# When the delta-net decay matrices and row broadcasts are built, relative to the staggered gate computation

A Trainium2 kernel in Tile, reviewed for correctness before it was run.

## The reference

~~~python
import math
import jax, jax.numpy as jnp
from jax import lax
import numpy as np
D_MODEL = 2048
BATCH = 1
SEQ = 512
DEPTH = 1
ML_HEADS = 8
ML_QK_DIM = D_MODEL // 2 // ML_HEADS
ML_V_DIM = D_MODEL // ML_HEADS
ML_QK_WIDTH = ML_HEADS * ML_QK_DIM
ML_WIDTH = ML_HEADS * ML_V_DIM
GATE_SOFTCAP = 15.0
DN_HEADS = 16
DN_HEAD_DIM = D_MODEL // DN_HEADS
DN_WIDTH = DN_HEADS * DN_HEAD_DIM
CONV_WIDTH = 4
CHUNK = 64
NORM_EPS = 1e-6
IN_SIZES = (ML_QK_WIDTH, ML_QK_WIDTH, ML_WIDTH, ML_WIDTH, ML_WIDTH, ML_HEADS, ML_HEADS,
            3 * DN_WIDTH, DN_WIDTH, DN_HEADS, DN_HEADS,
            D_MODEL, D_MODEL)
IN_DIM = sum(IN_SIZES)
OUT_DIM = ML_WIDTH + DN_WIDTH
kernel_name = "hybrid_mlstm_gdn_gated_merge"
def _rmsnorm(x, w=None):
    xf = x.astype(jnp.float32)
    y = xf * lax.rsqrt(jnp.mean(xf * xf, axis=-1, keepdims=True) + NORM_EPS)
    return y if w is None else y * w.astype(jnp.float32)
def _l2norm(x):
    return x * lax.rsqrt(jnp.sum(x * x, axis=-1, keepdims=True) + NORM_EPS)
def _heads(t, n):
    b, s, _ = t.shape
    return t.reshape(b, s, n, -1).transpose(0, 2, 1, 3)
def _merge_heads(t):
    b, h, s, d = t.shape
    return t.transpose(0, 2, 1, 3).reshape(b, s, h * d)
def _chunks(t):
    b, h, s = t.shape[:3]
    t = t.reshape(b, h, s // CHUNK, CHUNK, *t.shape[3:])
    return jnp.moveaxis(t, 2, 0)
def _unchunk(t):
    nc, b, h, l, d = t.shape
    return jnp.moveaxis(t, 0, 2).reshape(b, h, nc * l, d)
def _softcap(t):
    return GATE_SOFTCAP * jnp.tanh(t / GATE_SOFTCAP)
def _mlstm_chunkwise(q, k, v, i_pre, logf):
    b_, h_, s_, dk = q.shape
    dv = v.shape[-1]
    q = q * (dk ** -0.5)
    qc, kc, vc = _chunks(q), _chunks(k), _chunks(v)
    ic, fc = _chunks(i_pre), _chunks(logf)
    bcum = jnp.cumsum(fc, axis=-1)
    causal = jnp.tril(jnp.ones((CHUNK, CHUNK), dtype=bool))
    dmat = bcum[..., :, None] - bcum[..., None, :] + ic[..., None, :]
    dmat = jnp.where(causal, dmat, -jnp.inf)
    dmax = jnp.max(dmat, axis=-1)
    scores = jnp.einsum('cbhtd,cbhsd->cbhts', qc, kc)
    w_end = bcum[..., -1:] - bcum + ic
    w_end_max = jnp.max(w_end, axis=-1)
    def step(carry, inp):
        C, n, m = carry
        q_c, k_c, v_c, b_c, dm_c, dmax_c, sc_c, we_c, wem_c = inp
        inter_log = b_c + m[..., None]
        m_t = jnp.maximum(inter_log, dmax_c)
        inter_w = jnp.exp(inter_log - m_t)
        intra_w = jnp.exp(dm_c - m_t[..., None]) * sc_c
        num = (inter_w[..., None] * jnp.einsum('bhtd,bhde->bhte', q_c, C)
               + jnp.einsum('bhts,bhse->bhte', intra_w, v_c))
        den = inter_w * jnp.einsum('bhtd,bhd->bht', q_c, n) + jnp.sum(intra_w, axis=-1)
        h = num / jnp.maximum(jnp.abs(den), jnp.exp(-m_t))[..., None]
        m_new = jnp.maximum(b_c[..., -1] + m, wem_c)
        decay = jnp.exp(b_c[..., -1] + m - m_new)
        kw = k_c * jnp.exp(we_c - m_new[..., None])[..., None]
        C_new = decay[..., None, None] * C + jnp.einsum('bhsd,bhse->bhde', kw, v_c)
        n_new = decay[..., None] * n + jnp.sum(kw, axis=-2)
        return (C_new, n_new, m_new), h
    init = (jnp.zeros((b_, h_, dk, dv), jnp.float32),
            jnp.zeros((b_, h_, dk), jnp.float32),
            jnp.zeros((b_, h_), jnp.float32))
    _, hs = lax.scan(step, init, (qc, kc, vc, bcum, dmat, dmax, scores, w_end, w_end_max))
    return _unchunk(hs)
def _gated_delta_chunkwise(q, k, v, beta, g):
    b_, h_, s_, dk = q.shape
    dv = v.shape[-1]
    q = q * (dk ** -0.5)
    qc, kc, vc = _chunks(q), _chunks(k), _chunks(v)
    bc, gc = _chunks(beta), _chunks(g)
    gam = jnp.cumsum(gc, axis=-1)
    incl = jnp.tril(jnp.ones((CHUNK, CHUNK), dtype=bool))
    strict = jnp.tril(jnp.ones((CHUNK, CHUNK), dtype=bool), k=-1)
    rel = gam[..., :, None] - gam[..., None, :]
    decay_mat = jnp.where(incl, jnp.exp(jnp.where(incl, rel, 0.0)), 0.0)
    kk = jnp.einsum('cbhtd,cbhsd->cbhts', kc, kc)
    a_mat = jnp.where(strict, bc[..., :, None] * kk * decay_mat, 0.0)
    lhs = a_mat + jnp.eye(CHUNK, dtype=a_mat.dtype)
    rhs = jnp.concatenate([vc * bc[..., None], kc * (bc * jnp.exp(gam))[..., None]], axis=-1)
    sol = lax.linalg.triangular_solve(lhs, rhs, left_side=True, lower=True, unit_diagonal=True)
    w_val, w_k = sol[..., :dv], sol[..., dv:]
    qk = jnp.einsum('cbhtd,cbhsd->cbhts', qc, kc) * decay_mat
    q_dec = qc * jnp.exp(gam)[..., None]
    k_end = kc * jnp.exp(gam[..., -1:] - gam)[..., None]
    g_end = jnp.exp(gam[..., -1])
    def step(S, inp):
        wv, wk, qk_c, qd, ke, ge = inp
        u = wv - jnp.einsum('bhtd,bhde->bhte', wk, S)
        o = jnp.einsum('bhtd,bhde->bhte', qd, S) + jnp.einsum('bhts,bhse->bhte', qk_c, u)
        S_new = ge[..., None, None] * S + jnp.einsum('bhsd,bhse->bhde', ke, u)
        return S_new, o
    S0 = jnp.zeros((b_, h_, dk, dv), jnp.float32)
    _, os_ = lax.scan(step, S0, (w_val, w_k, qk, q_dec, k_end, g_end))
    return _unchunk(os_)
def _causal_conv_silu(x, w):
    kw = w.shape[0]
    s = x.shape[1]
    xp = jnp.pad(x, ((0, 0), (kw - 1, 0), (0, 0)))
    y = sum(w[j].astype(jnp.float32) * xp[:, j:j + s] for j in range(kw))
    return jax.nn.silu(y)
def _hybrid_layer(h, norm_w, w_in, ml_i_bias, ml_f_bias, ml_norm_w,
                  dn_conv_w, dn_a_log, dn_dt_bias, dn_norm_w, w_out):
    u = _rmsnorm(h, norm_w)
    proj = jnp.matmul(u, w_in.astype(jnp.float32))
    idx = np.cumsum(IN_SIZES)[:-1].tolist()
    (ml_q, ml_k, ml_v, ml_o, ml_z, ml_i, ml_f,
     dn_qkv, dn_z, dn_b, dn_a, gate_a, gate_b) = jnp.split(proj, idx, axis=-1)
    i_pre = _softcap(ml_i + ml_i_bias).transpose(0, 2, 1)
    logf = jax.nn.log_sigmoid(_softcap(ml_f + ml_f_bias)).transpose(0, 2, 1)
    h_a = _mlstm_chunkwise(_heads(ml_q, ML_HEADS), _heads(ml_k, ML_HEADS),
                           _heads(ml_v, ML_HEADS), i_pre, logf)
    h_a = _merge_heads(_rmsnorm(h_a)) * ml_norm_w.astype(jnp.float32)
    h_a = h_a * jax.nn.sigmoid(ml_o) * jax.nn.silu(ml_z)
    qkv = _causal_conv_silu(dn_qkv, dn_conv_w)
    dq, dk_, dv_ = jnp.split(qkv, 3, axis=-1)
    dq = _l2norm(_heads(dq, DN_HEADS))
    dk_ = _l2norm(_heads(dk_, DN_HEADS))
    dv_ = _heads(dv_, DN_HEADS)
    beta = jax.nn.sigmoid(dn_b).transpose(0, 2, 1)
    g = (-jnp.exp(dn_a_log.astype(jnp.float32))
         * jax.nn.softplus(dn_a + dn_dt_bias)).transpose(0, 2, 1)
    h_b = _gated_delta_chunkwise(dq, dk_, dv_, beta, g)
    h_b = _rmsnorm(h_b, dn_norm_w)
    h_b = _merge_heads(h_b) * jax.nn.silu(dn_z)
    w_out = w_out.astype(jnp.float32)
    y_a = jnp.matmul(h_a, w_out[:ML_WIDTH])
    y_b = jnp.matmul(h_b, w_out[ML_WIDTH:])
    return jax.nn.sigmoid(gate_a) * y_a + jax.nn.sigmoid(gate_b) * y_b
def setup_inputs(seed: int = 0) -> dict:
    key = jax.random.key(seed)
    ks = jax.random.split(key, 13)
    x = jax.random.normal(ks[0], (BATCH, SEQ, D_MODEL), jnp.float32)
    norm_w = 1.0 + 0.05 * jax.random.normal(ks[1], (DEPTH, D_MODEL), jnp.float32)
    w_in = jax.random.normal(ks[2], (DEPTH, D_MODEL, IN_DIM), jnp.float32) * D_MODEL ** -0.5
    ml_i_bias = 0.1 * jax.random.normal(ks[3], (DEPTH, ML_HEADS), jnp.float32)
    ml_f_bias = 3.0 + 0.5 * jax.random.normal(ks[4], (DEPTH, ML_HEADS), jnp.float32)
    ml_norm_w = 1.0 + 0.05 * jax.random.normal(ks[5], (DEPTH, ML_WIDTH), jnp.float32)
    dn_conv_w = jax.random.normal(ks[6], (DEPTH, CONV_WIDTH, 3 * DN_WIDTH), jnp.float32) * CONV_WIDTH ** -0.5
    dn_a_log = jnp.log(jax.random.uniform(ks[7], (DEPTH, DN_HEADS), jnp.float32, 1.0, 16.0))
    dt = jnp.exp(jax.random.uniform(ks[8], (DEPTH, DN_HEADS), jnp.float32,
                                    math.log(1e-3), math.log(1e-1)))
    dn_dt_bias = dt + jnp.log(-jnp.expm1(-dt))
    dn_norm_w = 1.0 + 0.05 * jax.random.normal(ks[9], (DEPTH, DN_HEAD_DIM), jnp.float32)
    w_out = jax.random.normal(ks[10], (DEPTH, OUT_DIM, D_MODEL), jnp.float32) * OUT_DIM ** -0.5
    final_norm_w = 1.0 + 0.05 * jax.random.normal(ks[11], (D_MODEL,), jnp.float32)
    return {"x": x, "norm_w": norm_w, "w_in": w_in, "ml_i_bias": ml_i_bias,
            "ml_f_bias": ml_f_bias, "ml_norm_w": ml_norm_w, "dn_conv_w": dn_conv_w,
            "dn_a_log": dn_a_log, "dn_dt_bias": dn_dt_bias, "dn_norm_w": dn_norm_w,
            "w_out": w_out, "final_norm_w": final_norm_w}
def reference(x, norm_w, w_in, ml_i_bias, ml_f_bias, ml_norm_w, dn_conv_w,
              dn_a_log, dn_dt_bias, dn_norm_w, w_out, final_norm_w):
    h = x
    for l in range(DEPTH):
        y = _hybrid_layer(h, norm_w[l], w_in[l], ml_i_bias[l], ml_f_bias[l], ml_norm_w[l],
                          dn_conv_w[l], dn_a_log[l], dn_dt_bias[l], dn_norm_w[l], w_out[l])
        h = h + y.astype(h.dtype)
    return _rmsnorm(h, final_norm_w).astype(x.dtype)
_drawn_inputs = setup_inputs
def setup_inputs(seed=0):
    import zlib
    import numpy as np
    out = dict(_drawn_inputs(seed))
    spreads = {}
    factors = {'ml_i_bias': 64.0, 'ml_norm_w': 8.0, 'dn_norm_w': 4.613}
    for name, (base, spread) in spreads.items():
        noise = np.random.default_rng([zlib.crc32(name.encode()), seed]).standard_normal(out[name].shape)
        drawn = base * np.exp(spread * noise) if base else spread * noise
        out[name] = __import__('jax').numpy.asarray(drawn.astype(out[name].dtype))
    for name, factor in factors.items():
        out[name] = (out[name] * factor).astype(out[name].dtype)
    return out
~~~

## The kernel before

This version read memory that it had not written, or went out of bounds:

~~~text
RuntimeError: Attempt to read data for sbuf tensor ngam_267 (id: 30) accessed memory that's uninitialized
~~~

~~~python
import math
from contextlib import ExitStack
import concourse.bass as bass
import concourse.tile as tile
from concourse import mybir
from concourse.masks import make_identity
from concourse._compat import with_exitstack
F32 = mybir.dt.float32
F32R = mybir.dt.float32r
AF = mybir.ActivationFunctionType
ALU = mybir.AluOpType
PSUM = mybir.MemoryType.PSUM if hasattr(mybir, "MemoryType") else bass.MemoryType.PSUM
DRAM = bass.MemoryType.DRAM
P = 128
S = 512
NC = S // P
D = 2048
KT = D // P
NB = 256
KP = 2
EPS = 1e-6
CAP = 15.0
MLH, DNH = 8, 16
ML_Q, ML_K, ML_V, ML_O, ML_Z = 0, 1024, 2048, 4096, 6144
ML_I = 8192
DN_Q, DN_K, DN_V, DN_Z = 8208, 10256, 12304, 14352
DN_B = 16400
GATE = 16432
BS = 32
NSYS = 32
UNITS = [("d", 0), ("d", 1), ("m", 0), ("d", 2), ("d", 3), ("m", 1),
         ("d", 4), ("d", 5), ("m", 2), ("d", 6), ("d", 7), ("m", 3)]
@with_exitstack
def hybrid_block(
    ctx: ExitStack,
    tc: tile.TileContext,
    x: bass.AP,
    norm_w: bass.AP,
    w_in: bass.AP,
    ml_i_bias: bass.AP,
    ml_f_bias: bass.AP,
    ml_norm_w: bass.AP,
    dn_conv_w: bass.AP,
    dn_a_log: bass.AP,
    dn_dt_bias: bass.AP,
    dn_norm_w: bass.AP,
    w_out: bass.AP,
    final_norm_w: bass.AP,
    out: bass.AP,
):
    nc = tc.nc
    ctx.enter_context(tc.manual_schedule(engines={mybir.EngineType.PE}))
    V, A, G, T = nc.vector, nc.scalar, nc.gpsimd, nc.tensor
    cp = ctx.enter_context(tc.tile_pool(name="cp", bufs=1))
    wp = ctx.enter_context(tc.tile_pool(name="wp", bufs=4))
    dr = ctx.enter_context(tc.tile_pool(name="dr", bufs=1, space=DRAM))
    rows_d = dr.tile([32, S], F32, tag="rows", name="rows_d")
    h_d = dr.tile([2 * KT, P, S], F32, tag="hd", name="h_d")
    tg_d = dr.tile([NC, P, 2 * D], F32, tag="tgd", name="tg_d")
    ident = cp.tile([P, P], F32, tag="ident", name="ident")
    make_identity(nc, ident)
    ones2 = cp.tile([P, 2], F32, tag="ones2", name="ones2")
    G.memset(ones2, 1.0)
    convc = cp.tile([P, 192], F32, tag="convc", name="convc")
    normc = cp.tile([P, 33], F32, tag="normc", name="normc")
    bia = cp.tile([P, 48], F32, tag="bia", name="bia")
    def load_params(tp, psp):
        nr = tp.tile([33, P], F32, tag="prow", name="nrow")
        nc.scalar.dma_start(nr[0:16, :], norm_w.rearrange("(a p) -> a p", p=P))
        nc.scalar.dma_start(nr[16:32, :], ml_norm_w.rearrange("(a p) -> a p", p=P))
        nc.scalar.dma_start(nr[32:33, :], dn_norm_w.rearrange("(a p) -> a p", p=P))
        cv = dn_conv_w.rearrange("j (a p) -> (j a) p", p=P)
        crs = []
        for i in range(2):
            cr = tp.tile([96, P], F32, tag="crow", name=f"crow{i}", bufs=2)
            nc.scalar.dma_start(cr, cv[i * 96:(i + 1) * 96, :])
            crs.append(cr)
        o = 0
        for ap, n in ((ml_i_bias, MLH), (ml_f_bias, MLH), (dn_a_log, DNH), (dn_dt_bias, DNH)):
            nc.scalar.dma_start(bia[:, o:o + n], ap.partition_broadcast(P))
            o += n
        pt = psp.tile([P, 512], F32, tag="wk", name="pprm")
        T.transpose(pt[:, 0:33], nr, ident[0:33, 0:33])
        for i in range(2):
            T.transpose(pt[:, 64 + 96 * i:160 + 96 * i], crs[i], ident[0:96, 0:96])
        V.tensor_copy(normc[:, 0:16], pt[:, 0:16])
        V.tensor_scalar(out=normc[:, 16:32], in0=pt[:, 16:32], scalar1=0.25, scalar2=None, op0=ALU.mult)
        V.tensor_scalar(out=normc[:, 32:33], in0=pt[:, 32:33], scalar1=0.5, scalar2=None, op0=ALU.mult)
        V.tensor_scalar(out=convc, in0=pt[:, 64:256], scalar1=0.5, scalar2=None, op0=ALU.mult)
    def split_hi(hi, src):
        A.copy(hi, src)
    def split_lo(lo, src, hi):
        V.tensor_tensor(out=lo, in0=src, in1=hi.bitcast(F32), op=ALU.subtract)
    def load_w(ap, nk, ncol):
        with tc.high_priority(offset=4000):
            raw = wp.tile([P, nk, ncol], F32, tag="wr", name="wr")
            hi = wp.tile([P, nk, ncol], F32R, tag="wh", name="wh")
            lo = wp.tile([P, nk, ncol], F32R, tag="wl", name="wl")
            nc.sync.dma_start(raw, ap.rearrange("(k p) n -> p k n", p=P))
            split_hi(hi, raw)
            split_lo(lo, raw, hi)
        return hi, lo
    def win_piece(kt0, col0):
        return load_w(w_in[kt0 * P:(kt0 + KP) * P, col0:col0 + NB], KP, NB)
    clock = {"t": 0}
    active = []
    def start(gen, wait=0):
        active.append([gen, clock["t"] + wait])
    def tick():
        clock["t"] += 1
        for r in list(active):
            if r[1] <= clock["t"]:
                try:
                    r[1] = clock["t"] + (next(r[0]) or 2)
                except StopIteration:
                    active.remove(r)
    ups = ExitStack()
    up = ups.enter_context(tc.tile_pool(name="up", bufs=1, side="right"))
    uh = up.tile([P, KT, S], F32R, tag="uh", name="uh")
    ul = up.tile([P, KT, S], F32R, tag="ul", name="ul")
    pss = ctx.enter_context(ExitStack())
    psj = pss.enter_context(tc.tile_pool(name="psj", bufs=3, space=PSUM))
    psw = pss.enter_context(tc.tile_pool(name="psw", bufs=3, space=PSUM))
    pso = pss.enter_context(tc.tile_pool(name="pso", bufs=2, space=PSUM))
    def proj_cm(col0, before=None):
        ps = [psj.tile([P, S], F32, tag="pj", name="pj") for _ in range(2)]
        for kt0 in range(0, KT, KP):
            hi, lo = win_piece(kt0, col0)
            if before is not None:
                before(kt0)
            for j in range(2):
                for k in range(KP):
                    kt = kt0 + k
                    wsl = slice(j * P, (j + 1) * P)
                    T.matmul(ps[j], hi[:, k, wsl], uh[:, kt, :], start=(kt == 0), stop=False)
                    T.matmul(ps[j], hi[:, k, wsl], ul[:, kt, :], start=False, stop=False)
                    T.matmul(ps[j], lo[:, k, wsl], uh[:, kt, :], start=False, stop=(kt == KT - 1))
                tick()
        return ps
    def proj_tm(col0):
        ps = [psj.tile([P, 2, NB], F32, tag="pj", name="pjt") for _ in range(2)]
        for kt0 in range(0, KT, KP):
            hi, lo = win_piece(kt0, col0)
            for c in range(NC):
                for k in range(KP):
                    kt = kt0 + k
                    o = ps[c // 2][:, c % 2, :]
                    tsl = slice(c * P, (c + 1) * P)
                    T.matmul(o, uh[:, kt, tsl], hi[:, k, :], start=(kt == 0 and c % 2 == 0), stop=False,
                             skip_group_check=True)
                    T.matmul(o, uh[:, kt, tsl], lo[:, k, :], start=False, stop=False, skip_group_check=True)
                    T.matmul(o, ul[:, kt, tsl], hi[:, k, :], start=False, stop=(kt == KT - 1),
                             skip_group_check=True)
                if c % 2:
                    tick()
        return ps
    p0s = ExitStack()
    p0 = p0s.enter_context(tc.tile_pool(name="p0", bufs=1))
    xts = []
    for c in range(NC):
        xt = p0.tile([P, D], F32, tag=f"x{c}", name=f"xt{c}")
        nc.sync.dma_start(xt, x[c * P:(c + 1) * P, :])
        xts.append(xt)
    load_params(p0, psw)
    ss = p0.tile([P, NC], F32, tag="ss", name="ss")
    rs = p0.tile([P, NC], F32, tag="rs", name="rs")
    mhalf = cp.tile([P, NC], F32, tag="mhalf", name="mhalf")
    G.memset(mhalf, -0.5)
    half = cp.tile([P, 2, NC], F32, tag="half", name="half")
    G.memset(half, 0.5)
    for c in range(NC):
        jk = p0.tile([P, D], F32, tag="jk", name="jk", bufs=1)
        A.activation(jk, xts[c], AF.Square, accum_out=ss[:, c:c + 1])
        V.tensor_scalar(out=rs[:, c:c + 1], in0=ss[:, c:c + 1], scalar1=1.0 / D, scalar2=EPS,
                        op0=ALU.mult, op1=ALU.add)
        G.tensor_tensor(out=rs[:, c:c + 1], in0=rs[:, c:c + 1], in1=mhalf[:, c:c + 1], op=ALU.pow)
        V.tensor_scalar(out=xts[c], in0=xts[c], scalar1=rs[:, c:c + 1], scalar2=None, op0=ALU.mult)
    def make_u(kt):
        pool, tg = ((psw, "wk"), (pso, "o"))[kt % 2]
        pt = pool.tile([P, S], F32, tag=tg, name="put")
        for c in range(NC):
            T.transpose(pt[:, c * P:(c + 1) * P], xts[c][:, kt * P:(kt + 1) * P], ident)
        A.activation(uh[:, kt, :], pt, AF.Copy, scale=normc[:, kt:kt + 1])
        V.scalar_tensor_tensor(out=ul[:, kt, :], in0=pt, scalar=normc[:, kt:kt + 1],
                               in1=uh[:, kt, :].bitcast(F32), op0=ALU.mult, op1=ALU.subtract)
    for kt in range(KT):
        make_u(kt)
    p0s.close()
    wks = ExitStack()
    wk = wks.enter_context(tc.tile_pool(name="wkp", bufs=2))
    acol = cp.tile([P, NC, MLH], F32, tag="acol", name="acol")
    emcol = cp.tile([P, NC, MLH], F32, tag="emcol", name="emcol")
    ngam = cp.tile([P, NC, DNH], F32, tag="ngam", name="ngam")
    negeg = cp.tile([P, NC, DNH], F32, tag="negeg", name="negeg")
    beta = cp.tile([P, NC, DNH], F32, tag="beta", name="beta")
    def gates():
        wg = wk.tile([P, KT, 48], F32, tag="aq", name="wg", bufs=4)
        wgh = wk.tile([P, KT, 48], F32R, tag="aq", name="wgh", bufs=4)
        wgl = wk.tile([P, KT, 48], F32R, tag="aq", name="wgl", bufs=4)
        nc.scalar.dma_start(wg[:, :, 0:16], w_in[:, ML_I:ML_I + 16].rearrange("(k p) n -> p k n", p=P))
        nc.scalar.dma_start(wg[:, :, 16:48], w_in[:, DN_B:DN_B + 32].rearrange("(k p) n -> p k n", p=P))
        split_hi(wgh, wg)
        split_lo(wgl, wg, wgh)
        yield 1
        pgt = psw.tile([P, NC, 48], F32, tag="wk", name="pgt")
        for c in range(NC):
            tsl = slice(c * P, (c + 1) * P)
            for kt in range(KT):
                T.matmul(pgt[:, c, :], uh[:, kt, tsl], wgh[:, kt, :], start=(kt == 0), stop=False)
                T.matmul(pgt[:, c, :], uh[:, kt, tsl], wgl[:, kt, :], start=False, stop=False)
                T.matmul(pgt[:, c, :], ul[:, kt, tsl], wgh[:, kt, :], start=False, stop=(kt == KT - 1))
        sml = wk.tile([P, 10, NC, 24], F32, tag="big", name="sml", bufs=3)
        gt = wk.tile([P, NC, 48], F32, tag="big", name="gt", bufs=3)
        V.tensor_copy(gt, pgt)
        tb = sml[:, 0, :, 0:16]
        A.activation(tb, gt[:, :, 16:32], AF.Tanh, scale=0.5)
        V.tensor_scalar(out=beta, in0=tb, scalar1=0.5, scalar2=0.5, op0=ALU.mult, op1=ALU.add)
        cf = sml[:, 1, :, 0:16]
        V.tensor_tensor(out=cf, in0=gt[:, :, 0:16], in1=bia[:, 0:16].unsqueeze(1).to_broadcast([P, NC, 16]), op=ALU.add)
        A.activation(cf, cf, AF.Tanh, scale=1.0 / CAP)
        y, e, z, z2, sr, sp = (sml[:, i] for i in range(2, 8))
        V.tensor_scalar(out=y[:, :, 0:8], in0=cf[:, :, 8:16], scalar1=-CAP, scalar2=None, op0=ALU.mult)
        V.tensor_tensor(out=y[:, :, 8:24], in0=gt[:, :, 32:48], in1=bia[:, 32:48].unsqueeze(1).to_broadcast([P, NC, 16]), op=ALU.add)
        V.tensor_scalar(out=cf[:, :, 0:8], in0=cf[:, :, 0:8], scalar1=CAP, scalar2=None, op0=ALU.mult)
        V.scalar_tensor_tensor(out=e, in0=y, scalar=-1.0, in1=y, op0=ALU.mult, op1=ALU.max)
        A.activation(e, e, AF.Exp, scale=-1.0)
        V.tensor_scalar(out=z, in0=e, scalar1=2.0, scalar2=None, op0=ALU.add)
        V.reciprocal(z, z)
        V.tensor_tensor(out=z, in0=z, in1=e, op=ALU.mult)
        V.tensor_tensor(out=z2, in0=z, in1=z, op=ALU.mult)
        V.tensor_scalar(out=sr, in0=z2, scalar1=2.0 / 17.0, scalar2=2.0 / 15.0, op0=ALU.mult, op1=ALU.add)
        for n in (13, 11, 9, 7, 5, 3, 1):
            V.tensor_tensor(out=sr, in0=sr, in1=z2, op=ALU.mult)
            V.tensor_scalar(out=sr, in0=sr, scalar1=2.0 / n, scalar2=None, op0=ALU.add)
        V.tensor_tensor(out=sr, in0=sr, in1=z, op=ALU.mult)
        V.scalar_tensor_tensor(out=sp, in0=y, scalar=0.0, in1=sr, op0=ALU.max, op1=ALU.add)
        V.tensor_scalar(out=sp[:, :, 0:8], in0=sp[:, :, 0:8], scalar1=-1.0, scalar2=None, op0=ALU.mult)
        ea = sml[:, 8, 0, 0:16]
        A.activation(ea, bia[:, 16:32], AF.Exp)
        V.scalar_tensor_tensor(out=sp[:, :, 8:24], in0=sp[:, :, 8:24], scalar=-1.0,
                               in1=ea.unsqueeze(1).to_broadcast([P, NC, 16]), op0=ALU.mult, op1=ALU.mult)
        yield 10
        pri = psw.tile([P, S], F32, tag="wk", name="pri")
        prf = psw.tile([P, S], F32, tag="wk", name="prf")
        prg = pso.tile([P, S], F32, tag="o", name="prg")
        for c in range(NC):
            tsl = slice(c * P, (c + 1) * P)
            T.transpose(pri[0:MLH, tsl], cf[:, c, 0:8], ident)
            T.transpose(prf[0:MLH, tsl], sp[:, c, 0:8], ident)
            T.transpose(prg[0:DNH, tsl], sp[:, c, 8:24], ident)
        def row(n, name, tag="g"):
            return wk.tile([n, S], F32, tag=tag, name=name, bufs=2 if tag in ("ke", "dm") else 4)
        ir, fr, gr = row(MLH, "ir"), row(MLH, "fr"), row(DNH, "gr", "dm")
        A.copy(ir, pri[0:MLH, :])
        V.tensor_copy(fr, prf[0:MLH, :])
        V.tensor_copy(gr, prg[0:DNH, :])
        msk = row(DNH, "msk", "ke")
        G.memset(msk, 1.0)
        G.memset(msk.rearrange("p (c t) -> p c t", t=P)[:, :, 0:1], 0.0)
        br, mr, gam = row(MLH, "br"), row(MLH, "mr"), row(DNH, "gam", "dm")
        V.tensor_tensor_scan(out=gam, data0=msk, data1=gr, initial=0.0, op0=ALU.mult, op1=ALU.add)
        nc.scalar.dma_start(rows_d[16:32, :], gam)
        V.tensor_tensor_scan(out=br, data0=msk[0:MLH, :], data1=fr, initial=0.0, op0=ALU.mult, op1=ALU.add)
        V.tensor_tensor_scan(out=mr, data0=fr, data1=ir, initial=0.0, op0=ALU.add, op1=ALU.max)
        nr, iw, ar, er = row(MLH, "nr", "ke"), row(MLH, "iw", "vn"), row(MLH, "ar", "vn"), row(MLH, "er", "vn")
        V.tensor_tensor(out=nr, in0=br, in1=mr, op=ALU.subtract)
        V.tensor_tensor(out=ar, in0=ir, in1=br, op=ALU.subtract)
        A.activation(er, mr, AF.Exp, scale=-1.0)
        A.activation(iw[:, 0:P], nr[:, 0:P], AF.Exp)
        for c in range(1, NC):
            A.activation(iw[:, c * P:(c + 1) * P], nr[:, c * P:(c + 1) * P], AF.Exp, bias=mr[:, c * P - 1:c * P])
        nc.scalar.dma_start(rows_d[0:8, :], nr)
        nc.scalar.dma_start(rows_d[8:16, :], iw)
        yield 6
        pc = psw.tile([P, NC, 32], F32, tag="wk", name="pc")
        for c in range(NC):
            tsl = slice(c * P, (c + 1) * P)
            T.transpose(pc[:, c, 16:32], gam[:, tsl], ident[0:DNH, 0:DNH])
            T.transpose(pc[:, c, 0:8], ar[:, tsl], ident[0:MLH, 0:MLH])
            T.transpose(pc[:, c, 8:16], er[:, tsl], ident[0:MLH, 0:MLH])
        A.activation(negeg, pc[:, :, 16:32], AF.Exp)
        V.tensor_scalar(out=ngam, in0=pc[:, :, 16:32], scalar1=-1.0, scalar2=None, op0=ALU.mult)
        V.tensor_scalar(out=negeg, in0=negeg, scalar1=-1.0, scalar2=None, op0=ALU.mult)
        V.tensor_copy(acol, pc[:, :, 0:8])
        V.tensor_copy(emcol, pc[:, :, 8:16])
    NYP, NTB = 3, 2
    yps, tbs, tas = [], [], []
    for i in range(NYP):
        t = wk.tile([P, S + 3], F32, tag=f"yp{i}", name=f"yp{i}", bufs=1)
        G.memset(t[:, 0:3], 0.0)
        yps.append(t)
    for i in range(NTB):
        t = wk.tile([P, NC, P], F32, tag=f"tb{i}", name=f"tb{i}", bufs=1)
        G.memset(t, 0.0)
        tbs.append(t)
        t = wk.tile([64, NC, 64], F32, tag=f"ta{i}", name=f"ta{i}", bufs=1)
        G.memset(t, 0.0)
        tas.append(t)
    cnt = {"yp": 0, "tb": 0}
    def row_bcast(r, name):
        t = wk.tile([P, NC, P], F32, tag="rb", name=name, bufs=3)
        G.dma_start(t.rearrange("p c t -> p (c t)"), rows_d[r, :].partition_broadcast(P))
        return t
    def bc(col, n):
        return col.unsqueeze(2).to_broadcast([P, NC, n])
    def conv_silu(ps, ct, dst):
        yp = yps[cnt["yp"] % NYP]
        cnt["yp"] += 1
        A.copy(yp[:, 3:S + 3], ps)
        V.tensor_scalar(out=dst, in0=yp[:, 3:S + 3], scalar1=convc[:, 144 + ct:145 + ct], scalar2=None, op0=ALU.mult)
        for j in (2, 1, 0):
            V.scalar_tensor_tensor(out=dst, in0=yp[:, j:j + S], scalar=convc[:, 48 * j + ct:48 * j + ct + 1], in1=dst,
                                   op0=ALU.mult, op1=ALU.add)
        th = wk.tile([P, S], F32, tag="th", name="th", bufs=3)
        A.activation(th, dst, AF.Tanh)
        V.scalar_tensor_tensor(out=dst, in0=th, scalar=1.0, in1=dst, op0=ALU.add, op1=ALU.mult)
    def silu2(ps, dst):
        th = wk.tile([P, S], F32, tag="th", name="thz", bufs=3)
        A.copy(dst, ps)
        A.activation(th, ps, AF.Tanh, scale=0.5)
        V.scalar_tensor_tensor(out=dst, in0=th, scalar=1.0, in1=dst, op0=ALU.add, op1=ALU.mult)
    def token_norms(kq, which, u, key):
        sqs = []
        for j in range(2):
            sq = wk.tile([P, S], F32, tag="th", name="sq", bufs=3)
            A.activation(sq, kq[j][:, which, :], AF.Square)
            sqs.append(sq)
        yield 5
        pn = psw.tile([P, 2, NC, 2], F32, tag="wk", name="pn")
        for j in range(2):
            for c in range(NC):
                T.matmul(pn[:, j, c, :], sqs[j][:, c * P:(c + 1) * P], ones2, start=True, stop=True)
        u[key] = pn[:, :, :, 0]
    def dn_front_k(hs, kq, u):
        yield from token_norms(kq, 0, u, "k2")
        nk = wk.tile([P, 2, NC], F32, tag="nk", name="nk")
        cs = wk.tile([P, 2, NC], F32, tag="cs", name="cs")
        V.tensor_scalar(out=nk, in0=u["k2"], scalar1=EPS, scalar2=None, op0=ALU.add)
        V.reciprocal(cs, nk)
        for j in range(2):
            V.tensor_tensor(out=cs[:, j, :], in0=cs[:, j, :], in1=beta[:, :, hs[j]], op=ALU.mult)
        u["nk"] = nk
        for j in range(2):
            dm, eg, ge = u["dm"][j]
            G.tensor_tensor(out=dm, in0=dm, in1=bc(cs[:, j, :], P), op=ALU.mult)
            kec = wk.tile([P, NC], F32, tag="kec", name="kec", bufs=4)
            G.tensor_copy(kec, dm[:, :, P - 1])
            u["kec"].append(kec)
        G.tensor_tensor(out=nk, in0=nk, in1=half, op=ALU.pow)
        yield 3
        ld = dr.tile([2 * NC, 4, BS, BS], F32, tag="ld", name="ld", bufs=2)
        for j in range(2):
            aq = wk.tile([P, NC, 2, P], F32, tag="aq", name="aq", bufs=4)
            u["aq"].append(aq)
            pk = psw.tile([P, NC, P], F32, tag="wk", name="pk")
            for c in range(NC):
                tsl = slice(c * P, (c + 1) * P)
                T.matmul(pk[:, c, :], kq[j][:, 0, tsl], kq[j][:, 0, tsl], start=True, stop=True)
            V.tensor_tensor(out=aq[:, :, 0, :], in0=pk, in1=u["dm"][j][0], op=ALU.mult)
            for b in range(4):
                bs = slice(b * BS, (b + 1) * BS)
                G.dma_start(ld[j * NC:(j + 1) * NC, b, :, :].rearrange("c s t -> s c t"), aq[bs, :, 0, bs])
            yield 1
        ls = wk.tile([NSYS, BS, BS], F32, tag="big", name="ls", bufs=3)
        G.dma_start(ls, ld.rearrange("g b s t -> (g b) s t"))
        xi = wk.tile([NSYS, BS, BS], F32, tag="big", name="xi", bufs=3)
        xif = xi.rearrange("p t m -> p (t m)")
        G.memset(xif, 0.0)
        G.memset(xif[:, 0:BS * BS:BS + 1], 1.0)
        yield 4
        for i in range(BS - 1):
            n, m = BS - 1 - i, i + 1
            tmp = wk.tile([NSYS, 256], F32, tag="tmp", name="tmp")
            tv = tmp[:, 0:n * m].rearrange("p (a b) -> p a b", b=m)
            V.tensor_tensor(out=tv, in0=ls[:, i, i + 1:BS].unsqueeze(2).to_broadcast([NSYS, n, m]),
                            in1=xi[:, i, 0:m].unsqueeze(1).to_broadcast([NSYS, n, m]), op=ALU.mult)
            V.tensor_tensor(out=xi[:, i + 1:BS, 0:m], in0=xi[:, i + 1:BS, 0:m], in1=tv, op=ALU.subtract)
            if i % 2:
                yield 1
        xt = wk.tile([NSYS, BS, BS], F32, tag="big", name="xt", bufs=3)
        G.tensor_copy(xt, xi.rearrange("p t m -> p m t"))
        xd = dr.tile([2, 2 * NC, P, BS], F32, tag="xd", name="xd", bufs=2)
        G.dma_start(xd[0].rearrange("g (b t) m -> (g b) t m", t=BS), xi)
        G.dma_start(xd[1].rearrange("g (b t) m -> (g b) t m", t=BS), xt)
        tn = wk.tile([P, 2 * NC, BS], F32, tag="tn", name="tn", bufs=1)
        tt = wk.tile([P, 2 * NC, BS], F32, tag="tt", name="tt", bufs=1)
        G.dma_start(tn, xd[0].rearrange("g p m -> p g m"))
        G.dma_start(tt, xd[1].rearrange("g p m -> p g m"))
        u.update(tn=tn, tt=tt)
    def dn_front_q(hs, kq, u):
        yield from token_norms(kq, 1, u, "q2")
        qe = wk.tile([P, 2, NC], F32, tag="qe", name="qe")
        V.tensor_scalar(out=qe, in0=u["q2"], scalar1=EPS, scalar2=EPS * P, op0=ALU.add, op1=ALU.mult)
        u["qe"] = qe
        for j in range(2):
            pk = psw.tile([P, NC, P], F32, tag="wk", name="pqk")
            for c in range(NC):
                tsl = slice(c * P, (c + 1) * P)
                T.matmul(pk[:, c, :], kq[j][:, 0, tsl], kq[j][:, 1, tsl], start=True, stop=True)
            dm, eg, ge = u["dm"][j]
            V.tensor_tensor(out=u["aq"][j][:, :, 1, :], in0=pk, in1=dm, op=ALU.mult)
            qt = kq[j][:, 1, :].rearrange("p (c t) -> p c t", t=P)
            G.tensor_tensor(out=qt, in0=qt, in1=eg, op=ALU.mult)
            u["qt"].append(qt)
            yield 1
    def dn_back(j, hs, kq, u):
        h = hs[j]
        aq, qt, kec, ge = u["aq"][j], u["qt"][j], u["kec"][j], u["dm"][j][2]
        nk, qe = u["nk"], u["qe"]
        pk = psw.tile([P, NC, P], F32, tag="wk", name="pkt")
        for c in range(NC):
            T.transpose(pk[:, c, :], kq[j][:, 0, c * P:(c + 1) * P], ident)
        ke = wk.tile([P, NC, P], F32, tag="ke", name="ke")
        V.tensor_tensor(out=ke, in0=pk, in1=bc(kec, P), op=ALU.mult)
        yield 1
        pv = psw.tile([P, NC, P], F32, tag="wk", name="pvt")
        for c in range(NC):
            T.transpose(pv[:, c, :], u["vt"][j][:, c * P:(c + 1) * P], ident)
        vn = wk.tile([P, NC, P], F32, tag="vn", name="vn", bufs=4)
        V.tensor_tensor(out=vn, in0=pv, in1=bc(nk[:, j, :], P), op=ALU.mult)
        yield 1
        tnj, ttj = u["tn"][:, j * NC:(j + 1) * NC, :], u["tt"][:, j * NC:(j + 1) * NC, :]
        tb = tbs[cnt["tb"] % NTB]
        ta = tas[cnt["tb"] % NTB]
        cnt["tb"] += 1
        for b in range(4):
            bs = slice(b * BS, (b + 1) * BS)
            G.tensor_copy(tb[bs, :, bs], ttj[bs])
        for b in range(2):
            bs = slice(b * BS, (b + 1) * BS)
            G.tensor_copy(ta[bs, :, bs], tnj[bs])
        p1 = psw.tile([P, NC, BS], F32, tag="wk", name="p1")
        for q in range(2):
            a0, a1 = slice(64 * q, 64 * q + 32), slice(64 * q + 32, 64 * q + 64)
            for c in range(NC):
                T.matmul(p1[a1, c, :], aq[a0, c, 0, a1], tnj[a0, c, :], start=True, stop=True)
        s1 = wk.tile([P, NC, BS], F32, tag="s1", name="s1")
        for q in range(2):
            a1 = slice(64 * q + 32, 64 * q + 64)
            A.mul(s1[a1], p1[a1], -1.0)
        yield 2
        p2 = psw.tile([P, 2, NC, BS], F32, tag="wk", name="p2")
        for c in range(NC):
            for q in range(2):
                a0, a1 = slice(64 * q, 64 * q + 32), slice(64 * q + 32, 64 * q + 64)
                T.matmul(p2[a0, 0, c, :], s1[a1, c, :], ttj[a1, c, :], start=True, stop=True)
            T.matmul(p2[32:64, 1, c, :], ttj[32:64, c, :], s1[32:64, c, :], start=True, stop=True)
        for q in range(2):
            a0, a1 = slice(64 * q, 64 * q + 32), slice(64 * q + 32, 64 * q + 64)
            A.copy(tb[a0, :, a1], p2[a0, 0])
        V.tensor_copy(ta[32:64, :, 0:32], p2[32:64, 1])
        yield 2
        p3 = psw.tile([P, NC, 64], F32, tag="wk", name="p3")
        for c in range(NC):
            T.matmul(p3[64:128, c, :], aq[0:64, c, 0, 64:128], ta[:, c, :], start=True, stop=True)
        s3 = wk.tile([P, NC, 64], F32, tag="s3", name="s3")
        A.mul(s3[64:128], p3[64:128], -1.0)
        yield 2
        p4 = psw.tile([P, NC, 64], F32, tag="wk", name="p4")
        for c in range(NC):
            T.matmul(p4[0:64, c, :], s3[64:128, c, :], tb[64:128, c, 64:128], start=True, stop=True)
        V.tensor_copy(tb[0:64, :, 64:128], p4[0:64])
        yield 2
        po = pso.tile([P, NC, P], F32, tag="o", name="po")
        ssq = wk.tile([P, NC], F32, tag="ssq", name="ssq")
        st = None
        for c in range(NC):
            tsl = slice(c * P, (c + 1) * P)
            if st is None:
                r = vn[:, c, :]
            else:
                pr = psw.tile([P, P], F32, tag="wk", name="pr")
                T.matmul(pr, kq[j][:, 0, tsl], st, start=True, stop=True)
                r = wk.tile([P, P], F32, tag="r", name="r")
                V.scalar_tensor_tensor(out=r, in0=pr, scalar=negeg[:, c, h:h + 1], in1=vn[:, c, :],
                                       op0=ALU.mult, op1=ALU.add)
                T.matmul(po[:, c, :], qt[:, c, :], st, start=True, stop=False)
                yield 2
            pw = psw.tile([P, P], F32, tag="wk", name="pw")
            T.matmul(pw, tb[:, c, :], r, start=True, stop=True)
            w = wk.tile([P, P], F32, tag="w", name="w")
            A.copy(w, pw)
            yield 2
            if c < NC - 1:
                pst = psw.tile([P, P], F32, tag="wk", name="pst")
                T.matmul(pst, ke[:, c, :], w, start=True, stop=True)
                sn = wk.tile([P, P], F32, tag="st", name="st", bufs=4)
                if st is None:
                    V.tensor_copy(sn, pst)
                else:
                    V.scalar_tensor_tensor(out=sn, in0=st, scalar=ge[:, c:c + 1], in1=pst,
                                           op0=ALU.mult, op1=ALU.add)
            T.matmul(po[:, c, :], aq[:, c, 1, :], w, start=(st is None), stop=True)
            if c < NC - 1:
                st = sn
                yield 2
        jk = wk.tile([P, P], F32, tag="jk", name="jk", bufs=1)
        for c in range(NC):
            A.activation(jk, po[:, c, :], AF.Square, accum_out=ssq[:, c:c + 1])
        V.scalar_tensor_tensor(out=ssq, in0=ssq, scalar=1.0 / P, in1=qe[:, j, :], op0=ALU.mult, op1=ALU.add)
        rsd = wk.tile([P, NC], F32, tag="rsd", name="rsd")
        G.tensor_tensor(out=rsd, in0=ssq, in1=mhalf, op=ALU.pow)
        os_ = wk.tile([P, NC, P], F32, tag="os", name="os")
        V.tensor_tensor(out=os_, in0=po, in1=bc(rsd, P), op=ALU.mult)
        yield 5
        pt = psw.tile([P, S], F32, tag="wk", name="pot")
        for c in range(NC):
            T.transpose(pt[:, c * P:(c + 1) * P], os_[:, c, :], ident)
        ht = u["g"][j]
        V.scalar_tensor_tensor(out=ht, in0=pt, scalar=normc[:, 32:33], in1=ht, op0=ALU.mult, op1=ALU.mult)
        G.dma_start(h_d[KT + h], ht)
    def dn_unit(p):
        hs = (2 * p, 2 * p + 1)
        dcol = p * NB
        u = {"aq": [], "qt": [], "kec": [], "vt": [], "g": [], "dm": []}
        kq = [wk.tile([P, 2, S], F32, tag="kq", name=f"kq{h}", bufs=4) for h in hs]
        ps = proj_cm(DN_K + dcol)
        for j in range(2):
            conv_silu(ps[j], 16 + hs[j], kq[j][:, 0, :])
        for j in range(2):
            h = hs[j]
            rb = row_bcast(16 + h, "gb")
            dm = wk.tile([P, NC, P], F32, tag="dm", name="dm")
            G.affine_select(out=dm, in_=rb, pattern=[[0, NC], [1, P]], channel_multiplier=-1, base=0,
                            compare_op=ALU.is_ge, fill=-1e30)
            A.activation(rb, rb, AF.Exp)
            ge = wk.tile([P, NC], F32, tag="ge", name="ge", bufs=4)
            V.tensor_copy(ge, rb[:, :, P - 1])
            for c in range(NC):
                A.activation(dm[:, c, :], dm[:, c, :], AF.Exp, bias=ngam[:, c, h:h + 1])
            u["dm"].append((dm, rb, ge))
        start(dn_front_k(hs, kq, u))
        ps = proj_cm(DN_Q + dcol)
        for j in range(2):
            conv_silu(ps[j], hs[j], kq[j][:, 1, :])
        start(dn_front_q(hs, kq, u))
        ps = proj_cm(DN_V + dcol)
        for j in range(2):
            vt = wk.tile([P, S], F32, tag="vn", name="vt", bufs=4)
            conv_silu(ps[j], 32 + hs[j], vt)
            u["vt"].append(vt)
        ps = proj_cm(DN_Z + dcol)
        for j in range(2):
            g = wk.tile([P, S], F32, tag="g", name="gz", bufs=4)
            silu2(ps[j], g)
            u["g"].append(g)
        start(dn_back(0, hs, kq, u), 4)
        start(dn_back(1, hs, kq, u), 5)
    def ml_rec(j, hs, kq, u):
        h = hs[j]
        v1 = u["v1"][j]
        kT, qT = kq[j][:, 0, :], kq[j][:, 1, :]
        em, iwb = u["em"][j]
        psc = psw.tile([P, NC, P], F32, tag="wk", name="psc")
        for c in range(NC):
            tsl = slice(c * P, (c + 1) * P)
            T.matmul(psc[:, c, :], kT[:, tsl], qT[:, tsl], start=True, stop=True)
        qi = qT.rearrange("p (c t) -> p c t", t=P)
        G.tensor_tensor(out=qi, in0=qi, in1=iwb, op=ALU.mult)
        w = wk.tile([P, NC, P], F32, tag="vn", name="wm", bufs=4)
        V.tensor_tensor(out=w, in0=psc, in1=em, op=ALU.mult)
        yield 1
        pk = psw.tile([P, NC, P], F32, tag="wk", name="mpk")
        for c in range(NC):
            T.transpose(pk[:, c, :], kT[:, c * P:(c + 1) * P], ident)
        kw = wk.tile([P, NC, P], F32, tag="ke", name="kw")
        V.tensor_tensor(out=kw, in0=pk, in1=em[:, :, P - 1:P].to_broadcast([P, NC, P]), op=ALU.mult)
        yield 2
        hm = [wk.tile([P, NC, P], F32, tag="os", name="hm") for _ in range(2)]
        c1 = None
        for c in range(NC):
            pn = pso.tile([P, NB + 1], F32, tag="o", name="pnum")
            T.matmul(pn, w[:, c, :], v1[:, c, :], start=True, stop=(c1 is None))
            if c1 is not None:
                T.matmul(pn, qi[:, c, :], c1, start=False, stop=True)
            yield 1
            if c < NC - 1:
                pcs = psw.tile([P, NB + 1], F32, tag="wk", name="pcs")
                T.matmul(pcs, kw[:, c, :], v1[:, c, :], start=True, stop=True)
                cn = wk.tile([P, NB + 1], F32, tag="c1", name="c1")
                if c1 is None:
                    V.tensor_copy(cn, pcs)
                else:
                    V.scalar_tensor_tensor(out=cn, in0=c1, scalar=iwb[:, c, P - 1:P], in1=pcs,
                                           op0=ALU.mult, op1=ALU.add)
                c1 = cn
            jk = wk.tile([P, NB], F32, tag="jk", name="mjk", bufs=1)
            sm = wk.tile([P, 4], F32, tag="sm", name="sm", bufs=4)
            A.activation(jk, pn[:, 0:NB], AF.Square, accum_out=sm[:, 0:1])
            V.tensor_copy(sm[:, 1:2], pn[:, NB:NB + 1])
            V.scalar_tensor_tensor(out=sm[:, 2:3], in0=sm[:, 1:2], scalar=-1.0, in1=sm[:, 1:2],
                                   op0=ALU.mult, op1=ALU.max)
            V.tensor_tensor(out=sm[:, 2:3], in0=sm[:, 2:3], in1=emcol[:, c, h:h + 1], op=ALU.max)
            V.scalar_tensor_tensor(out=sm[:, 2:3], in0=sm[:, 2:3], scalar=EPS, in1=sm[:, 2:3],
                                   op0=ALU.mult, op1=ALU.mult)
            V.scalar_tensor_tensor(out=sm[:, 2:3], in0=sm[:, 0:1], scalar=1.0 / NB, in1=sm[:, 2:3],
                                   op0=ALU.mult, op1=ALU.add)
            G.tensor_tensor(out=sm[:, 3:4], in0=sm[:, 2:3], in1=mhalf[:, 0:1], op=ALU.pow)
            for i in range(2):
                V.tensor_scalar(out=hm[i][:, c, :], in0=pn[:, i * P:(i + 1) * P], scalar1=sm[:, 3:4],
                                scalar2=None, op0=ALU.mult)
            yield 4 if c < NC - 1 else 7
        u["hm"][j] = hm
    def ml_fin(j, hs, u):
        h = hs[j]
        hm = u["hm"][j]
        for i in range(2):
            pt = psw.tile([P, S], F32, tag="wk", name="mpt")
            for c in range(NC):
                T.transpose(pt[:, c * P:(c + 1) * P], hm[i][:, c, :], ident)
            kt = 2 * h + i
            ht = u["g"][j][i]
            V.scalar_tensor_tensor(out=ht, in0=pt, scalar=normc[:, 16 + kt:17 + kt], in1=ht,
                                   op0=ALU.mult, op1=ALU.mult)
            G.dma_start(h_d[kt], ht)
            yield 2
    def ml_both(hs, kq, u):
        for j in range(2):
            yield from ml_rec(j, hs, kq, u)
            yield from ml_fin(j, hs, u)
    def ml_unit(p):
        hs = (2 * p, 2 * p + 1)
        qcol, vcol = p * NB, 2 * p * NB
        u = {"v1": [], "em": [], "g": [], "hm": {}}
        kq = [wk.tile([P, 2, S], F32, tag="kq", name=f"mkq{h}", bufs=4) for h in hs]
        ps = proj_cm(ML_Q + qcol)
        for j in range(2):
            A.mul(kq[j][:, 1, :], ps[j], float(P) ** -0.5)
        ps = proj_cm(ML_K + qcol)
        for j in range(2):
            A.copy(kq[j][:, 0, :], ps[j])
        for j in range(2):
            g = [wk.tile([P, S], F32, tag="g", name="mg", bufs=4) for _ in range(2)]
            ps = proj_cm(ML_Z + vcol + j * NB)
            for i in range(2):
                silu2(ps[i], g[i])
            ps = proj_cm(ML_O + vcol + j * NB)
            for i in range(2):
                th = wk.tile([P, S], F32, tag="th", name="tho", bufs=3)
                A.activation(th, ps[i], AF.Tanh, scale=0.5)
                V.scalar_tensor_tensor(out=g[i], in0=th, scalar=1.0, in1=g[i], op0=ALU.add, op1=ALU.mult)
            u["g"].append(g)
        for j in range(2):
            ps = proj_tm(ML_V + vcol + j * NB)
            v1 = wk.tile([P, NC, NB + 1], F32, tag="aq", name="v1", bufs=4)
            G.memset(v1[:, :, NB:NB + 1], 1.0)
            for i in range(2):
                A.copy(v1[:, 2 * i:2 * i + 2, 0:NB], ps[i])
            u["v1"].append(v1)
            h = hs[j]
            rb = row_bcast(h, "nrb")
            iwb = row_bcast(8 + h, "iwb")
            em = wk.tile([P, NC, P], F32, tag="dm", name="em")
            G.affine_select(out=em, in_=rb, pattern=[[0, NC], [1, P]], channel_multiplier=-1, base=0,
                            compare_op=ALU.is_ge, fill=-1e30)
            for c in range(NC):
                A.activation(em[:, c, :], em[:, c, :], AF.Exp, bias=acol[:, c, h:h + 1])
            u["em"].append((em, iwb))
        start(ml_both(hs, kq, u), 5)
    start(gates())
    for kind, p in UNITS:
        (dn_unit if kind == "d" else ml_unit)(p)
    hh, hl = {}, {}
    def load_h(pool, base):
        hh[base] = pool.tile([P, KT, S], F32R, tag="hh", name=f"hh{base}")
        hl[base] = pool.tile([P, KT, S], F32R, tag="hl", name=f"hl{base}")
        for k in range(KT):
            raw = wp.tile([P, S], F32, tag="wr", name="hr")
            nc.sync.dma_start(raw, h_d[base + k])
            split_hi(hh[base][:, k, :], raw)
            split_lo(hl[base][:, k, :], raw, hh[base][:, k, :])
            yield 2
    h1s = ctx.enter_context(ExitStack())
    closed = False
    for b in range(2 * D // NB):
        ps = proj_tm(GATE + b * NB)
        for i in range(2):
            tg = wp.tile([P, 2, NB], F32, tag="tg", name="tgs", bufs=3)
            A.activation(tg, ps[i], AF.Tanh, scale=0.5)
            G.dma_start(tg_d[2 * i:2 * i + 2, :, b * NB:(b + 1) * NB].rearrange("c p n -> p c n"), tg)
        if not active and not closed:
            closed = True
            wks.close()
            h1p = h1s.enter_context(tc.tile_pool(name="h1p", bufs=1))
            start(load_h(h1p, 0))
            bp = h1s.enter_context(tc.tile_pool(name="bp", bufs=1))
            hf = bp.tile([P, NC, D], F32, tag="hf", name="hf")
            for c in range(NC):
                G.dma_start(hf[:, c, :], x[c * P:(c + 1) * P, :])
    while active:
        tick()
    ups.close()
    h2p = h1s.enter_context(tc.tile_pool(name="h2p", bufs=1, side="right"))
    ssf = bp.tile([P, NC, 4], F32, tag="ssf", name="ssf")
    NO = 512
    banks = (((psj, "pj"),) * 3 + ((psw, "wk"),), ((psw, "wk"),) * 2 + ((pso, "o"),) * 2)
    start(load_h(h2p, KT))
    for nb in range(D // NO):
        nsl = slice(nb * NO, (nb + 1) * NO)
        for br in range(2):
            base = br * KT
            ps = [pool.tile([P, NO], F32, tag=t, name="py") for pool, t in banks[br]]
            for kt in range(KT):
                hi, lo = load_w(w_out[(base + kt) * P:(base + kt + 1) * P, nsl], 1, NO)
                for c in range(NC):
                    tsl = slice(c * P, (c + 1) * P)
                    T.matmul(ps[c], hh[base][:, kt, tsl], hi[:, 0, :], start=(kt == 0), stop=False)
                    T.matmul(ps[c], hh[base][:, kt, tsl], lo[:, 0, :], start=False, stop=False)
                    T.matmul(ps[c], hl[base][:, kt, tsl], hi[:, 0, :], start=False, stop=(kt == KT - 1))
                    if c % 2:
                        tick()
            for c in range(NC):
                tg = wp.tile([P, NO], F32, tag="tg", name="tgl", bufs=3)
                G.dma_start(tg, tg_d[c, :, br * D + nb * NO:br * D + (nb + 1) * NO])
                V.scalar_tensor_tensor(out=tg, in0=tg, scalar=1.0, in1=ps[c], op0=ALU.add, op1=ALU.mult)
                V.scalar_tensor_tensor(out=hf[:, c, nsl], in0=tg, scalar=0.5, in1=hf[:, c, nsl],
                                       op0=ALU.mult, op1=ALU.add)
                if br == 1:
                    jk = wp.tile([P, NO], F32, tag="tg", name="fjk", bufs=3)
                    A.activation(jk, hf[:, c, nsl], AF.Square, accum_out=ssf[:, c, nb:nb + 1])
    fw = []
    for nb in range(D // NO):
        f = wp.tile([P, NO], F32, tag=("wr", "wh", "wl", "wr")[nb], name=f"fw{nb}")
        nc.sync.dma_start(f, final_norm_w[nb * NO:(nb + 1) * NO].partition_broadcast(P))
        fw.append(f)
    rf = bp.tile([P, NC], F32, tag="rf", name="rf")
    for c in range(NC):
        V.reduce_sum(out=rf[:, c:c + 1], in_=ssf[:, c, :], axis=mybir.AxisListType.X)
        V.tensor_scalar(out=rf[:, c:c + 1], in0=rf[:, c:c + 1], scalar1=1.0 / D, scalar2=EPS,
                        op0=ALU.mult, op1=ALU.add)
        G.tensor_tensor(out=rf[:, c:c + 1], in0=rf[:, c:c + 1], in1=mhalf[:, 0:1], op=ALU.pow)
        for nb in range(D // NO):
            nsl = slice(nb * NO, (nb + 1) * NO)
            V.scalar_tensor_tensor(out=hf[:, c, nsl], in0=hf[:, c, nsl], scalar=rf[:, c:c + 1], in1=fw[nb],
                                   op0=ALU.mult, op1=ALU.mult)
        nc.sync.dma_start(out[c * P:(c + 1) * P, :], hf[:, c, :])
_INS = ["x", "norm_w", "w_in", "ml_i_bias", "ml_f_bias", "ml_norm_w", "dn_conv_w",
        "dn_a_log", "dn_dt_bias", "dn_norm_w", "w_out", "final_norm_w"]
def kernel(**inputs):
    import numpy as _np
    import concourse.bacc as _bacc
    from concourse.bass_utils import run_bass_kernel_spmd as _run
    nc = _bacc.Bacc("TRN2", target_bir_lowering=False, num_devices=1)
    arrays, args = {}, []
    for name in _INS:
        a = _np.ascontiguousarray(inputs[name])
        if name != "final_norm_w":
            a = a.reshape(a.shape[1:])
        arrays[f"in_{name}_dram"] = a
        args.append(nc.dram_tensor(f"in_{name}_dram", a.shape, mybir.dt.from_np(a.dtype), kind="ExternalInput").ap())
    out = nc.dram_tensor("out_0_dram", (S, D), F32, kind="ExternalOutput").ap()
    with tile.TileContext(nc) as tc:
        hybrid_block(tc, *args, out)
    r = _run(nc, [arrays], core_ids=[0])
    return r.results[0]["out_0_dram"].reshape(1, S, D)
~~~

## The change

The gate computation runs as a staggered generator under the first two projections, so its per-token columns exist only after some ticks of the shared clock. The change moves the construction of the decay matrix `dm`, the broadcast row `rb` and the chunk-end decay `ge` out of `dn_unit` and into the start of `dn_front_k`. For the first unit that generator is started six ticks later, so that `ngam` is already written when the exponentials use it. Later units start it at once, as before.

~~~diff
--- before.py
+++ after.py
@@ -331,8 +331,20 @@
             for c in range(NC):
                 T.matmul(pn[:, j, c, :], sqs[j][:, c * P:(c + 1) * P], ones2, start=True, stop=True)
         u[key] = pn[:, :, :, 0]
     def dn_front_k(hs, kq, u):
+        for j in range(2):
+            h = hs[j]
+            rb = row_bcast(16 + h, "gb")
+            dm = wk.tile([P, NC, P], F32, tag="dm", name="dm")
+            G.affine_select(out=dm, in_=rb, pattern=[[0, NC], [1, P]], channel_multiplier=-1, base=0,
+                            compare_op=ALU.is_ge, fill=-1e30)
+            A.activation(rb, rb, AF.Exp)
+            ge = wk.tile([P, NC], F32, tag="ge", name="ge", bufs=4)
+            V.tensor_copy(ge, rb[:, :, P - 1])
+            for c in range(NC):
+                A.activation(dm[:, c, :], dm[:, c, :], AF.Exp, bias=ngam[:, c, h:h + 1])
+            u["dm"].append((dm, rb, ge))
         yield from token_norms(kq, 0, u, "k2")
         nk = wk.tile([P, 2, NC], F32, tag="nk", name="nk")
         cs = wk.tile([P, 2, NC], F32, tag="cs", name="cs")
         V.tensor_scalar(out=nk, in0=u["k2"], scalar1=EPS, scalar2=None, op0=ALU.add)
@@ -516,21 +528,9 @@
         kq = [wk.tile([P, 2, S], F32, tag="kq", name=f"kq{h}", bufs=4) for h in hs]
         ps = proj_cm(DN_K + dcol)
         for j in range(2):
             conv_silu(ps[j], 16 + hs[j], kq[j][:, 0, :])
-        for j in range(2):
-            h = hs[j]
-            rb = row_bcast(16 + h, "gb")
-            dm = wk.tile([P, NC, P], F32, tag="dm", name="dm")
-            G.affine_select(out=dm, in_=rb, pattern=[[0, NC], [1, P]], channel_multiplier=-1, base=0,
-                            compare_op=ALU.is_ge, fill=-1e30)
-            A.activation(rb, rb, AF.Exp)
-            ge = wk.tile([P, NC], F32, tag="ge", name="ge", bufs=4)
-            V.tensor_copy(ge, rb[:, :, P - 1])
-            for c in range(NC):
-                A.activation(dm[:, c, :], dm[:, c, :], AF.Exp, bias=ngam[:, c, h:h + 1])
-            u["dm"].append((dm, rb, ge))
-        start(dn_front_k(hs, kq, u))
+        start(dn_front_k(hs, kq, u), 6 if p == 0 else 0)
         ps = proj_cm(DN_Q + dcol)
         for j in range(2):
             conv_silu(ps[j], hs[j], kq[j][:, 1, :])
         start(dn_front_q(hs, kq, u))
~~~

## The check

The check is the build for the chip, then a run in the instruction-level simulator with its race detector on. The run must end, and the outputs must be finite and agree with the reference within bounds. The ways it can end:

A. it passes
B. a data race: two accesses to the same memory (SBUF, PSUM or DRAM) that nothing orders, a PSUM bank conflict among them
C. a semaphore race: a wait that different increments can meet, or an increment or clear that is not ordered with a wait and can change what the wait sees
D. deadlock or hang: instructions wait on each other for ever, whether the build finds the cycle, the simulator stops, or the run times out
E. NaN or inf turns up in an output or on the way
F. wrong values: finite, but they differ from the reference by more than the check allows
G. a read of memory that was never written or still holds another tile's data, or an access out of bounds
H. the build refuses the kernel: no space, an operand or instruction that the hardware rules do not allow, or a check of the builder such as low-precision accumulation
I. the chip stops the program with an error

## The review, before the run

**Order of `ngam`, the value read too early before.** `proj_cm` ticks once per `j`, so one call makes 8 x 2 = 16 ticks. `start(gates())` puts its first step at tick 1. With `yield 1`, `yield 10` and `yield 6`, its segments run at ticks 1, 2, 12 and 18.
- `ngam`, `negeg`, `acol` and `emcol` are written in the last segment, at tick 18.
- The old code read `ngam` right after the K projection, at tick 16.
- `start(dn_front_k(hs, kq, u), 6 if p == 0 else 0)` gives 16 + 6 = 22, so the read is emitted after the write and Tile sees a true dependency.
- `rows_d[16:32]` is written at tick 12 and `beta` at tick 2. Both precede tick 22.
- Units with `p > 0` start at tick 64 or later.

**Python order of `u["dm"]` and `u["aq"]`.** For `p == 0`, `dn_front_k` runs at ticks 22, 27, 30, 31, 32, then 36 to about 51. `u["dm"]` is filled at 22, and `u["aq"]` at 30 and 31. `dn_front_q` starts at 32, runs at 33, and first touches `u["aq"][0]` and `u["dm"][0]` at 38. `dn_back` starts at 68 and 69, after `u.update(tn=tn, tt=tt)`. All lists are filled in time. In later units the generator keeps its old ticks; only the decay block moves, to the generator's first tick.

**Slots of `rb` (3) and `dm` (2).** The order of first writes per tag is unchanged: gate rows, d0, d1, m0, d2 and so on. The tight case is a d unit after an m unit that ends at tick T.
- `em` of head 0 is last read at T+6. `em` of head 1 is read until T+36, because `ml_both` runs the heads in sequence.
- The second `dm` of the d unit therefore waits, and its `pk`, emitted at T+26, holds one of three `psw` slots until then.
- The PE work up to T+36 (`mpt`, `psc`, `mpk`) can use the other two slots. None of it depends on that `dm`, so there is no cycle.
- The second `gb` row can need the slot of `iwb` for head 0. Its last read is at T+19, and no PE instruction before that needs the row.
- The previous order had the same waits and got through the build.

**Other tags.** `ge` and `kec` have 4 slots for two units of two heads. `aq`, `kq`, `vn`, `g` and `th` keep their order. No tag or size is new, so SBUF use does not grow.

**Overwrite of `rb`.** `affine_select` reads `rb` before `A.activation(rb, rb, AF.Exp)`. `ge` and `eg` want the exponential and come after it. Tile tracks these accesses.

**PSUM accumulation.** `proj_tm` sets start only at `kt == 0 and c % 2 == 0`. The second column half then finds its bits cleared and overwrites, which matches the Trainium skill's PSUM page. `po[:, c, :]` closes its group before the next `c` opens one.

**Numerics.**
- The mask keeps t >= s, and `exp(gam_t - gam_s)` is bounded by 1; masked entries give `exp(-1e30)`, which is 0.
- Folding `beta/|k|^2` into `dm` agrees with `vn` scaled by `nk`, with `ke` taken from `kec`, and with `aq[..., 1, :]`.
- `qe` carries the q norm and the 1/128 scale into the epsilon correctly.
- mLSTM uses `em = exp(b_t - m_t + i_s - b_s)` and `emcol = exp(-m)`, which match the reference.
- Projections use three float32r products of hi/lo splits.

**Late phase.** `load_h(h2p, KT)` emits its 16 pieces by the 31st tick. The first branch supplies 32 ticks before `hh[KT]` is read.

**Least trust.** The margin between tick 18 and tick 22 rests on hand-counted yields. The code past the old failure has also not been shown to run to its end in this form, so the `em`/`dm` slot wait and the final tolerance stay slightly open.

Chances: A 0.81, B 0.02, C 0.01, D 0.05, E 0.01, F 0.05, G 0.03, H 0.02, I 0.00.

Forecast: A

## The result

The version passed the check.

## Why

**The read of `ngam`.** The run before the change stopped on `ngam_267` read while uninitialized, and the tick count explains it. One `proj_cm` ticks 8 x 2 = 16 times. `gates()` runs its segments at ticks 1, 2, 12 and 18, because it yields 1, 10 and 6. `V.tensor_scalar(out=ngam, ...)` is in the last segment.

The old loop stood in `dn_unit` right after the first K projection, so `bias=ngam[:, c, h:h + 1]` was emitted at tick 16. Tile orders conflicting accesses as the code emits them. A read emitted before the write has no producer to wait for.

Now the loop opens `dn_front_k`, and `start(dn_front_k(hs, kq, u), 6 if p == 0 else 0)` places it at 16 + 6 = 22. The write is already emitted, so the read depends on it. The other inputs come earlier: `rows_d[16:32, :]` at tick 12 and `beta` at tick 2.

**The slip on either side.** By counting, waits from 2 to 14 would do.
- A wait of 0 or 1 puts the first segment at tick 17, so the old fault returns. At 2 both run in tick 18, and `gates` comes first in `active`.
- `u["aq"]` gets its two entries 8 and 9 ticks after the first segment, at 30 and 31 here. `dn_front_q` indexes them at 38 and 39. A wait of 15 would put the first entry at 39, and the list index would fail while the kernel is built.
- Moving the loop with no wait would also have failed, since tick 17 is still before 18.

None of these variants was run.

**Later consumers.** `u.update(tn=tn, tt=tt)` is reached at about tick 51, and `dn_back` starts at 68 and 69. Delaying the first unit therefore leaves it room.

**Slots of `dm`.** Tag `dm` has two slots. Take a d unit that follows an m unit ending at tick T.
- In code order the second `dm` is first written at T+17 by `G.affine_select`. The holder of its slot, `em` of head 1, is read later in the code, at T+35 and T+36.
- The waiter is that `affine_select`, and it waits for those reads. They need `psc` and `mpk`, which follow `mpt` of head 0 on the PE. `mpt` needs `hm`, which needs the `G.tensor_tensor(... op=ALU.pow)` steps up to T+24.
- So GpSimd must issue the `pow` steps of T+19 and T+24 ahead of an `affine_select` emitted before them. `manual_schedule(engines={mybir.EngineType.PE})` names only the PE, so the scheduler may do this.
- Had GpSimd been held to code order, the same chain would close into a cycle (not run).

A slot deadlock is found at the build. The old version, with the same slot order, got past that stage to its read error, and this version passed.

**In place on `rb`.** `affine_select` reads the raw row before `A.activation(rb, rb, AF.Exp)`, and `ge` is copied after it. Swapping the first two would feed exponentials into the mask and give wrong values, possibly infinite ones (not run).

**Not settled.** The evidence does not show which slots the scheduler gave, how long the waits lasted, the error against the bound, or the run time.

## On a chip

The pass says nothing measured about accuracy on silicon: the decay matrices rest on ScalarE `Exp`, which the Trainium skill's page "ScalarE: Activation LUTs" reports as up to 165 ULP off on hardware for inputs in [1, 2), a range that the arguments here, gate sums and their differences of about 0 or below, do not reach, and how closely the simulator models that is not shown. The same holds for the float32r products and the GpSimd `pow`, for which nothing is shown.

## The review in hindsight

The step that decided it was counting the clock: `gates()` at 1, 2, 12 and 18, the old read at 16, the new one at 22. The review then checked the other side as well, setting `u["aq"]` at 30 and 31 against its use at 38.

One real gap lies in the slot argument. For the d unit after an m unit, the review closed the `em`/`dm` wait by looking at PE work and `psw` slots only. It did not trace the GpSimd queue, where the waiting `affine_select` is emitted before `pow` steps on which its own slot's release depends. What leaves that case a way out is that only the PE is under `manual_schedule`; the passing build shows that an order was found. The review's remark that the earlier order had the same waits and got through the build covered the point indirectly, and the forecast was right.

## What to carry to other kernels

When work is spread over generators on a shared clock, list the tick at which each segment emits its reads and writes. A consumer emitted before its producer is not made to wait for it, however large the later slack looks, as the uninitialized read of `ngam` showed. When delaying a consumer, also work out the first tick at which each of its own outputs is used. For a slot whose holder is read later in the code than the waiter's first write, trace every engine in the release chain and note which ones the scheduler may reorder.
